# A change to a kernel

A Trainium2 kernel in raw Bass. Each change is traced through the code before it is run; then its result is given, and at the end why.

## The inputs

From the reference program:

~~~python
D_MODEL = 1024
BATCH = 1
SEQ = 256
DEPTH = 2
DEC_BATCH = 8
DEC_SEQ = 1
PAST_LEN = 2048
PAGE_SIZE = 128
D_POOL = D_MODEL // 2
N_POOL_GROUPS = 4
POOL_GROUP = D_POOL // N_POOL_GROUPS
POOL_WINDOWS = (2, 4, 8, 16)
POOL_BUF = max(POOL_WINDOWS) - 1
D_CONV = D_MODEL // 2
CONV_WIDTH = 31
CONV_BUF = CONV_WIDTH - 1
D_LRU = D_MODEL // 2
N_LRU_BLOCKS = 8
LRU_BLOCK = D_LRU // N_LRU_BLOCKS
LRU_CONV_WIDTH = 4
LRU_CONV_BUF = LRU_CONV_WIDTH - 1
LRU_C = 8.0
N_BRANCH = 3
IN_COLS = D_POOL + 2 * D_CONV + 2 * D_LRU + N_BRANCH * D_MODEL
D_FF = 2816
N_EXPERTS = 8
TOP_K = 2
D_EXPERT = 3584
N_DENSE = (DEPTH + 1) // 2
N_MOE = DEPTH // 2
ALPHA = (2.0 * DEPTH) ** 0.25
BETA = (8.0 * DEPTH) ** -0.25
LN_EPS = 1e-5
kernel_name = "hybrid_pool_conformer_rglru_decoder_step"
~~~

The reference program's inputs, by name, type and shape:

~~~text
x_prompt: float32 [1, 256, 1024]
x_sample: float32 [8, 1, 1024]
state_pool: float32 [2, 8, 15, 512]
state_conv: float32 [2, 8, 30, 512]
state_lru_conv: float32 [2, 8, 3, 512]
state_lru_h: float32 [2, 8, 512]
w_in: float32 [2, 1024, 5632]
b_gate: float32 [2, 3072]
w_pool: float32 [2, 4, 128, 128]
pool_scale: float32 [2, 512]
conv_w: float32 [2, 31, 512]
conv_b: float32 [2, 512]
conv_ln_g: float32 [2, 512]
conv_ln_b: float32 [2, 512]
lru_conv_w: float32 [2, 4, 512]
lru_conv_b: float32 [2, 512]
lru_wa: float32 [2, 8, 64, 64]
lru_ba: float32 [2, 512]
lru_wx: float32 [2, 8, 64, 64]
lru_bx: float32 [2, 512]
lru_lambda: float32 [2, 512]
w_br_pool: float32 [2, 512, 1024]
w_br_conv: float32 [2, 512, 1024]
w_br_lru: float32 [2, 512, 1024]
w_out: float32 [2, 1024, 1024]
ln1_g: float32 [2, 1024]
ln1_b: float32 [2, 1024]
ln2_g: float32 [2, 1024]
ln2_b: float32 [2, 1024]
ffn_w_gate: float32 [1, 1024, 2816]
ffn_w_up: float32 [1, 1024, 2816]
ffn_w_down: float32 [1, 2816, 1024]
moe_router: float32 [1, 1024, 8]
moe_w_gate: float32 [1, 8, 1024, 3584]
moe_w_up: float32 [1, 8, 1024, 3584]
moe_w_down: float32 [1, 8, 3584, 1024]
~~~

## The kernel

This version passes the check below. Parts that the changes do not touch are left out, as marked.

~~~python
from contextlib import ExitStack
import concourse.bass as bass
from concourse import mybir
P = 128
D = 1024
KT = D // P
TP, NS_ = 256, 8
T = TP + NS_
L = 2
C4 = 4
DB = C4 * P
CW, LW, PW = 31, 4, 16
WINDOWS = (2, 4, 8, 16)
# ... lines 14 to 21 left out
AHEAD = 5
# ... lines 23 to 27 left out
X = mybir.AxisListType.X
# ... lines 29 to 33 left out
IN_ORDER = [("glu", 2), ("val", 1), ("lru", 3), ("pool", 0), ("gelu", 4),
# ... lines 35 to 47 left out
BLOCKS = [[c for c in (b, b + 1) if c < NC] for b in range(0, NC, 2)]
# ... lines 49 to 76 left out
        for s, what in enumerate(IN_ORDER):
# ... lines 78 to 138 left out
def trunk_kernel(nc, A, O):
    place, base = psum_plan()
    order = visit_order()
    with ExitStack() as ctx:
# ... lines 143 to 153 left out
        zsq = sb("zsq", [P, KT, T])
# ... lines 155 to 157 left out
        pooled = z[:, C4:KT, :]
        win_s = sb("win_s", [P, L, C4, NS_, CW])
        pool_s = sb("pool_s", [P, L, C4, NS_, PW])
        lru_s = sb("lru_s", [P, L, C4, NS_, LW])
# ... lines 162 to 178 left out
        stat = sb("stat", [P, 3, T])
# ... lines 180 to 195 left out
        arena = sb("arena", [P, ARENA])
        at = [0]
        def carve(shape, dt=F32, start=None):
            n = 1
            for s in shape:
                n *= s
            words = n if dt == F32 else (n + 1) // 2
            o = at[0] if start is None else start
            at[0] = o + words
            assert at[0] <= ARENA
            v = arena[:, o:o + words]
            v = v.bitcast(dt)[:, 0:n] if dt != F32 else v
            if len(shape) == 2:
                v = v.rearrange("p (a b) -> p a b", a=shape[0])
            if len(shape) == 3:
                v = v.rearrange("p (a b c) -> p a b c", a=shape[0], b=shape[1])
            return v
        gates = carve([KT, T], start=0)
        glu = carve([C4, CW - 1 + TP])
        conv_at = at[0]
        conv = carve([C4, T])
        upool_at = at[0]
        upool = carve([C4, PW - 1 + TP])
# ... lines 219 to 221 left out
        ulru = carve([C4, LW - 1 + TP])
        rq = carve([C4, T], start=ulru_at)
        xc = carve([C4, T])
        ig = carve([C4, T])
        gelu = carve([C4, T])
        sg = carve([C4, T])
        a_lru = sg
        brh_at = at[0]
        brh = carve([C4, T], F16)
# ... lines 231 to 238 stand in the diff
        lru_rows = carve([L, DB])
        par_rows = carve([DB])
        pard_rows = carve([D])
        xs_rows = carve([D], start=brh_at)
# ... lines 243 to 259 left out
        gsel = carve([3, 2], F16)
        y_rows = carve([3, D], start=silu_at)
        by_count = carve([4, (NE - 1) ** 2], start=silu_at).rearrange("p a (b c) -> p a b c", b=NE - 1)
# ... lines 263 to 269 stand in the diff
        S = {n: sem(n) for n in names}
        stage_full = [sem(f"stage_full{i}") for i in range(SLOTS)]
        bank_full = [sem(f"bank_full{i}") for i in range(8)]
# ... lines 273 to 282 left out
        def read_out(eng, name):
            b, k = place[name]
            eng.wait_ge(bank_free[b], k + 1)
# ... lines 286 to 295 left out
        def vec(name, l, j):
            r = VEC_B.index(name) * L + l
            return par[:, j, r:r + 1]
        def conv_tap(l, j, k, n=1):
            r = len(VEC_B) * L + l * CW + k
            return par[:, j, r:r + n]
        def lru_tap(l, j, k, n=1):
# ... lines 303 to 315 left out
        def wh(slot, k, c0, c1, width=512):
            return w_hi[:, slot, k * width + c0:k * width + c1]
        def wl(slot, k, c0, c1, width=512):
            return w_lo[:, slot, k * width + c0:k * width + c1]
        class Steps:
            def __init__(self, eng, s):
                self.eng, self.sem, self.n = eng, s, 0
            def did(self, ins):
                self.n += 1
                ins.then_inc(self.sem, 1)
                return self.n
            def after(self, n):
                self.eng.wait_ge(self.sem, n)
            def then(self, ins):
                self.after(self.did(ins))
        def pre_piece(n):
# ... lines 332 to 334 left out
            if s < MIX:
                s, half = s // 2, s % 2
                what = IN_ORDER[s]
# ... lines 338 to 354 left out
        def visit_piece(e, m):
            kind, b, q = order[m]
# ... lines 357 to 361 left out
            width = 512 * len(BLOCKS[b])
# ... lines 363 to 370 left out
        for l in range(L):
            for s, what in enumerate(IN_ORDER):
                n = mixer_piece(l) + 2 * s
                branch = what[0] == "branch"
# ... lines 375 to 386 left out
        part_in_visit = [m for m, (kind, b, q) in enumerate(order)
                         if q < n_pieces(b) - 1 or (kind == "d" and b < NB - 1)]
        NPART = len(part_in_visit)
# ... lines 390 to 395 stand in the diff
        def _(sp):
            rows = A["x_prompt"][0].rearrange("(a p) n -> p a n", p=P)
            sp.dma_start(x_rows[:, :, 0:512], rows[:, :, 0:512]).then_inc(S["ld_x"], 16)
            sp.dma_start(xs_rows[0:NS_, :], A["x_sample"].rearrange("b s n -> (b s) n")).then_inc(S["ld_x"], 16)
            def load(src, tiles, width, slot):
                dst = stage[:, slot, 0:tiles * width].rearrange("p (k n) -> p k n", k=tiles)
                sp.dma_start(dst, src).then_inc(stage_full[slot], 16)
            def small_vectors():
                for i, name in enumerate(VEC_B):
                    sp.dma_start(par_rows[i * L:(i + 1) * L, :], A[name]).then_inc(S["ld_par"], 16)
                r = len(VEC_B) * L
                sp.dma_start(par_rows[r:r + L * CW, :], A["conv_w"].rearrange("l k n -> (l k) n")).then_inc(S["ld_par"], 16)
# ... lines 408 to 443 left out
        def _(pool):
            pool.wait_ge(S["ld_x2"], 16)
            for l in range(L):
# ... lines 447 to 454 left out
                pool.dma_start(lru_rows[24:24 + NS_, l, :], A["state_lru_h"][l]).then_inc(S["ld_state"], 16)
# ... lines 456 to 466 left out
                                       w[l].rearrange("(j h) c d -> h c j d", h=2)[h]).then_inc(S["ld_small"], 16)
            small(0)
            pool.dma_start(w_rt[:, :, :], A["moe_router"][0].rearrange("(k p) n -> p k n", p=P)
# ... lines 470 to 489 stand in the diff
                for j in range(C4):
                    src, w = upool[:, j, :], 1
                    E_ = PW - 1 + TP
                    while w < WINDOWS[j]:
                        dst = wsum[:, (w.bit_length() - 1) % 2, :]
                        lo_ = 2 * w - 1
                        own.then(G.tensor_tensor(dst[:, lo_:E_], src[:, lo_:E_], src[:, lo_ - w:E_ - w], ALU.add))
                        src, w = dst, 2 * w
                    mean = wsum[:, (w.bit_length() - 1) % 2, 0:TP]
                    own.then(G.tensor_scalar(mean, src[:, PW - 1:], 1.0 / w, None, ALU.mult))
# ... lines 500 to 511 stand in the diff
                    if j > 1:
                        pool.wait_ge(S["zadd"], q * (NSUM - 1) + j - 1)
                    G.tensor_tensor(zsqsum, zsq[:, 0, :] if j == 1 else zsqsum, zsq[:, j, :],
                                    ALU.add).then_inc(S["zadd"], 1)
                if q < 2:
                    for j in range(KT):
                        pool.wait_ge(S["nz_ready"], q * KT + j + 1)
                        nc.gpsimd.tensor_scalar(x[:, j, :], z[:, j, :], 1.0, vec_d(g, l, j), ALU.mult,
                                                ALU.add).then_inc(S["x_pool"], 1)
            for l in range(L):
                for j in range(C4):
                    read_out(pool, ("mix", l, 1, j))
# ... lines 524 to 554 stand in the diff
                if l + 1 < L:
                    filled(pool, ("pm", l, C4 - 1))
                    small(l + 1)
                read_out(pool, ("so", l))
                for dst, r0, r1 in ((O["conv_p"][l, 0], 0, 30), (O["pool_p"][l, 0], 30, 45), (O["lconv_p"][l, 0], 45, 48),
                                    (O["h_p"][l], 48, 49), (O["conv_s"][l, :, CW - 2, :], 49, 57),
                                    (O["pool_s"][l, :, PW - 2, :], 57, 65), (O["lconv_s"][l, :, LW - 2, :], 65, 73),
# ... lines 562 to 564 left out
                if l == 1:
                    pool.wait_ge(S["nz_ready"], 3 * KT)
                    for what in (yh[:, :], yl[:, :], onehot_t, gate_slot[:, :], xtl[:, 2, :], xth[:, 2, :]):
                        G.memset(what, 0.0).then_inc(S["rows_zeroed"], 1)
# ... lines 569 to 578 left out
        def _(pe):
# ... lines 580 to 586 left out
            for k in range(KT):
# ... lines 588 to 592 left out
                nc.tensor.transpose(o[:, TP:T], xs_rows[0:NS_, k * P:(k + 1) * P],
                                    ident[0:NS_, 0:NS_]).then_inc(full_of(("xT", k)), 1)
# ... lines 595 to 669 left out
            for l in range(L):
                b0 = mixer_piece(l)
                for s, what in enumerate(IN_ORDER):
                    kind = what[0]
                    if kind == "branch":
# ... lines 675 to 677 left out
                        else:
                            pe.wait_ge(S["br_ready"], (2 * l + {2: 1, 1: 2}[what[1]]) * C4)
                    for half in range(2):
# ... lines 681 to 692 left out
                        else:
# ... lines 694 to 696 left out
                            elif s == 0 and l:
                                rows_half(slot, names_, half, 512, lambda kk: pe.wait_ge(S["x_split"], KT + kk + 1))
                            elif s == 0:
                                rows_half(slot, names_, half, 512, lambda kk: read_out(pe, ("xT", kk)))
                            else:
                                rows_half(slot, names_, half, 512)
                        if s in (4, 5) and half == 0:
                            nm, w = ("ra", w_a) if s == 4 else ("ri", w_x)
# ... lines 705 to 717 stand in the diff
                    if s == 0 and l == 0:
                        params()
                    if s == 1 and l == 0:
                        states()
                    if s == 11:
                        pe.wait_ge(S["csq_done"], l + 1)
                        for nm, src in (("cmean", conv), ("csq", conv_sq)):
# ... lines 725 to 962 left out
        def _(act):
            fn = nc.scalar.activation
            def hi(n):
                tiles, width = pre_piece(n)[1:]
# ... lines 967 to 971 left out
            def norm(q, mean, l, b):
                mean_full(act, mean)
                fn(stat[:, 0, :], mean_ap(mean), ACT.Square).then_inc(S["m2_ready"], 1)
                act.wait_ge(S["var_ready"], q + 1)
                fn(stat[:, 2, :], stat[:, 1, :], ACT.Sqrt).then_inc(S["std_ready"], 1)
                if q == 2:
                    hi(PRE + AHEAD)
                for j in range(KT):
                    act.wait_ge(S["nz_ready"], q * KT + j + 1)
                    if q < 2:
                        fn(xh[:, j, :], z[:, j, :], ACT.Identity, bias=vec_d(b, l, j)).then_inc(S["x_hi"], 1)
                    else:
                        fn(x[:, j, :], z[:, j, :], ACT.Identity, bias=vec_d(b, l, j)).then_inc(S["norm_ready"], 1)
# ... lines 985 to 1032 left out
            for l in range(L):
                b0 = mixer_piece(l)
                for s, what in enumerate(IN_ORDER):
# ... lines 1036 to 1041 left out
                    kind = what[0]
                    if s == 14:
                        table(ACT.Sqrt)
                    if s in (4, 5):
                        if l:
                            act.wait_ge(S["x_pool"], 2 * KT)
                        table(ACT.Sigmoid)
                        nm, w, out = ("ra", "lru_ba", rt) if s == 4 else ("ri", "lru_bx", ig)
                        for j in range(C4):
                            n = (nm, l, j)
                            filled(act, n)
                            fn(out[:, j, :], bank(n)[:, 0:T], ACT.Sigmoid, bias=vec(w, l, j)).then_inc(free_of(n), 1)
                    if s == 4:
                        table(ACT.Gelu_apprx_tanh)
                    if s == 6:
                        for j in range(C4):
                            n = ("pm", l, j)
                            filled(act, n)
                            fn(brh[:, j, :], bank(n)[:, 0:T], ACT.Copy, scale=vec("pool_scale", l, j)
                               ).then_inc(S["bp_hi"], 1)
# ... lines 1062 to 1068 stand in the diff
                        o = bank(name)
                        if kind == "glu":
                            filled(act, name)
                            fn(sg[:, j, :], o[:, 0:T], ACT.Sigmoid, scale=1 / WS).then_inc(free_of(name), 1)
                        elif kind == "lru":
# ... lines 1074 to 1076 left out
                            fn(ulru[:, j, LW - 1:], o[:, 0:TP], ACT.Copy, scale=1 / WS)
                            fn(lru_s[:, l, j, :, LW - 1], o[:, TP:T], ACT.Copy, scale=1 / WS).then_inc(free_of(name), 1)
                        elif kind == "pool":
                            filled(act, name)
                            fn(upool[:, j, PW - 1:], o[:, 0:TP], ACT.Copy, scale=1 / WS)
                            fn(pool_s[:, l, j, :, PW - 1], o[:, TP:T], ACT.Copy, scale=1 / WS).then_inc(free_of(name), 1)
                        elif kind == "gelu":
                            filled(act, name)
                            fn(gelu[:, j, :], o[:, 0:T], ACT.Gelu_apprx_tanh, scale=1 / WS).then_inc(free_of(name), 1)
                        elif kind == "gate":
                            filled(act, name)
                            turn = {0: 0, 2: 1, 1: 2}[what[2]]
                            d = what[3] * 4 + j
                            if turn == 1:
# ... lines 1091 to 1098 stand in the diff
                        hi(b0 + 1 + AHEAD)
                        params()
                    if l == 0 and s == 1:
                        states()
# ... lines 1103 to 1114 left out
                    if s == 8:
                        act.wait_ge(S["hg_ready"], l + 1)
                        piece_done(act, b0 + 15)
                        for j in range(C4):
                            fn(brh[:, j, :], rq[:, j, :], ACT.Copy).then_inc(S["br_hi"], 1)
                    if s == 11:
                        filled(act, ("cmean", l))
                        fn(stat[:, 0, :], bank(("cmean", l))[:, 0:T], ACT.Square).then_inc(S["cm2_ready"], 1)
                        act.wait_ge(S["cvar_ready"], l + 1)
                        fn(stat[:, 2, :], stat[:, 1, :], ACT.Sqrt).then_inc(S["cstd_ready"], 1)
                        for j in range(C4):
                            act.wait_ge(S["cv_ready"], l * C4 + j + 1)
                            fn(conv_sq[:, j, :], conv[:, j, :], ACT.Silu, bias=vec("conv_ln_b", l, j),
                               scale=vec("conv_ln_g", l, j)).then_inc(S["silu_ready"], 1)
                        for j in range(C4):
                            act.wait_ge(S["silu_ready"], l * C4 + j + 1)
                            fn(brh[:, j, :], conv_sq[:, j, :], ACT.Copy).then_inc(S["br_hi"], 1)
                    if s == 13:
                        for d in range(KT):
                            act.wait_ge(S["mg_ready"], l * KT + d + 1)
# ... lines 1135 to 1140 left out
                    if kind == "out":
                        for j in range(4):
                            d = what[1] * 4 + j
                            read_out(act, ("mix", l, s, j))
                            fn(zsq[:, d, :], z[:, d, :], ACT.Square).then_inc(S["zsq_ready"], 1)
                norm(2 * l, ("mean", 2 * l), l, "ln1_b")
                if l == 0:
# ... lines 1148 to 1165 left out
                    for half in range(2):
# ... lines 1167 to 1171 left out
                        for j in range(4 * half, 4 * half + 4):
                            read_out(act, ("fd", j))
                            fn(zsq[:, j, :], z[:, j, :], ACT.Square).then_inc(S["zsq_ready"], 1)
# ... lines 1175 to 1204 left out
            def visit_done(at, m):
# ... lines 1206 to 1208 left out
                kind, b, q = order[m]
# ... lines 1210 to 1214 left out
            with act.Fori(0, nr) as r:
                for v in range(NE):
# ... lines 1217 to 1223 left out
                    for q in range(VISIT):
                        if q == 0:
                            y_hi(at)
                        kind, blk, part = order[q - 1] if q else ("", 0, 0)
# ... lines 1228 to 1232 left out
                        kind, blk, part = order[q - 2] if q > 1 else ("", 0, 0)
# ... lines 1234 to 1248 left out
            for j in range(KT):
                act.wait_ge(*in_visit(bank_free, 4 + j % 4, nv, j // 4))
                fn(zsq[:, j, :], z[:, j, :], ACT.Square).then_inc(S["zsq_ready"], 1)
# ... lines 1252 to 1262 left out
        def _(dve):
            V = nc.vector
            own = Steps(dve, S["dve"])
            def lo(n):
                tiles, width = pre_piece(n)[1:]
                sl = n % SLOTS
                dve.wait_ge(S["hi_done"], n + 1)
                V.scalar_tensor_tensor(w_lo[:, sl, 0:tiles * width], stage[:, sl, 0:tiles * width], WS,
                                       w_hi[:, sl, 0:tiles * width], ALU.mult, ALU.subtract).then_inc(S["lo_done"], 1)
            def norm(q, mean, msq, scale, l, g, bias):
                if mean[0] == "tail":
                    waits = [in_visit(bank_full, b, mean[2], 0) for b in (0, 1)]
                    read = [in_visit(bank_free, b, mean[2], 0) for b in (0, 1)]
                    mu, sq = ps[:, 0, 0:T], ps[:, 1, 0:T]
                else:
                    waits = [(full_of(n), place[n][1] + 1) for n in (mean, msq)]
                    read = [(free_of(n), place[n][1] + 1) for n in (mean, msq)]
                    mu, sq = bank(mean)[:, 0:T], bank(msq)[:, 0:T]
# ... lines 1281 to 1283 left out
                V.tensor_tensor(stat[:, 1, :], sq, stat[:, 0, :], ALU.subtract).then_inc(read[1][0], 1)
                dve.wait_ge(*read[1])
                V.tensor_scalar(stat[:, 1, :], stat[:, 1, :], 0.0, EPS * scale * scale, ALU.max,
                                ALU.add).then_inc(S["var_ready"], 1)
# ... lines 1288 to 1319 left out
            def x_lo(q, l, bias, j):
                dve.wait_ge(S["x_hi"], (q + 1) * KT + j + 1)
                V.scalar_tensor_tensor(xl[:, j, :], z[:, j, :], vec_d(bias, l, j), xh[:, j, :], ALU.add,
                                       ALU.subtract).then_inc(S["x_split"], 1)
# ... lines 1324 to 1356 left out
            for l in range(L):
                b0 = mixer_piece(l)
                tap_at = [0] * C4
                def conv_taps(k0, k1):
                    for k in range(k0, k1):
                        for j in range(DT):
                            w = conv_tap(l, j, k)
                            src = glu[:, j, k:k + TP]
                            if k == 0:
                                i = V.tensor_scalar(conv[:, j, 0:TP], src, w, vec("conv_b", l, j), ALU.mult, ALU.add)
                            else:
                                own.after(tap_at[j])
                                i = V.scalar_tensor_tensor(conv[:, j, 0:TP], src, w, conv[:, j, 0:TP],
                                                           ALU.mult, ALU.add)
                            if k == CW - 1:
# ... lines 1372 to 1379 stand in the diff
                        out = gates if done else merged
                        V.scalar_tensor_tensor(out[:, d, :], bank(name)[:, 0:T], 1 / WS, gates[:, d, :], ALU.mult,
                                               ALU.mult).then_inc(free_of(name), 1)
                        if done and d:
                            merge_sum(s, d - 1, done)
                        if then and d > 1:
                            then(d - 2)
                    if done:
                        merge_sum(s, KT - 1, done)
                    if then:
                        then(KT - 2)
                        then(KT - 1)
                def merge_sum(s, d, done):
                    read_out(dve, ("mix", l, s, d))
                    V.tensor_tensor(merged[:, d, :], merged[:, d, :], gates[:, d, :], ALU.add).then_inc(S[done], 1)
                def merged_lo(d):
                    dve.wait_ge(S["mg_hi"], l * KT + d + 1)
                    V.tensor_tensor(xl[:, d, :], merged[:, d, :], xh[:, d, :], ALU.subtract
                                    ).then_inc(S["mg_split"], 1)
                if l:
# ... lines 1400 to 1407 stand in the diff
                        for j in range(4):
                            name = ("mix", l, s, j)
                            gl = ("mix", l, 0, j)
                            read_out(dve, gl)
                            filled(dve, name)
                            o = bank(name)
                            V.scalar_tensor_tensor(glu[:, j, CW - 1:], o[:, 0:TP], 1 / WS, sg[:, j, 0:TP], ALU.mult,
# ... lines 1415 to 1422 left out
                        V.memset(ulru[:, :, 0:LW - 1], 0.0).then_inc(S["zeroed"], 1)
                        if l == 0:
                            softplus()
                    if s == 2:
                        dve.wait_ge(S["zeroed"], l + 1)
                        for k in range(LW):
                            for j in range(C4):
                                src = ulru[:, j, k:k + TP]
                                if k == 0:
                                    read_out(dve, ("mix", l, s, j))
                                    i = V.tensor_scalar(xc[:, j, 0:TP], src, lru_tap(l, j, k), vec("lru_conv_b", l, j),
                                                        ALU.mult, ALU.add)
                                else:
                                    own.after(tap_at[j])
                                    i = V.scalar_tensor_tensor(xc[:, j, 0:TP], src, lru_tap(l, j, k),
                                                               xc[:, j, 0:TP], ALU.mult, ALU.add)
                                if k == LW - 1:
# ... lines 1440 to 1445 stand in the diff
                        for j in range(C4):
                            n = ("pm", l, j)
                            dve.wait_ge(S["bp_hi"], l * C4 + j + 1)
                            V.scalar_tensor_tensor(brl[:, j, :], bank(n)[:, 0:T], vec("pool_scale", l, j),
                                                   brh[:, j, :], ALU.mult, ALU.subtract).then_inc(free_of(n), 1)
                        conv_taps(*TAPS_AT[s])
# ... lines 1452 to 1458 stand in the diff
                        own.did(V.memset(a_lru[:, :, 0:1], 0.0))
# ... lines 1460 to 1466 stand in the diff
                                                 ALU.add)
                        own.then(V.tensor_tensor(a_lru[:, :, TP:T], a_lru[:, :, TP:T], h0_s[:, l, :, :], ALU.mult))
                        V.tensor_tensor(hseq[:, :, TP:T], a_lru[:, :, TP:T], ig[:, :, TP:T],
                                        ALU.add).then_inc(S["h_ready"], 1)
                        dve.wait_ge(S["h_ready"], l + 1)
                        for j in range(C4):
                            read_out(dve, ("mix", l, 4, j))
                        V.tensor_tensor(rq, hseq, gelu, ALU.mult).then_inc(S["hg_ready"], 1)
                    if s == 8:
                        for j in range(C4):
                            dve.wait_ge(S["br_hi"], 2 * l * C4 + j + 1)
# ... lines 1478 to 1484 stand in the diff
                        filled(dve, ("csq", l))
                        dve.wait_ge(S["cm2_ready"], l + 1)
                        mu = bank(("cmean", l))[:, 0:T]
                        V.tensor_tensor(stat[:, 1, :], bank(("csq", l))[:, 0:T], stat[:, 0, :],
                                        ALU.subtract).then_inc(free_of(("csq", l)), 1)
                        read_out(dve, ("csq", l))
                        V.tensor_scalar(stat[:, 1, :], stat[:, 1, :], 0.0, EPS, ALU.max, ALU.add
                                        ).then_inc(S["cvar_ready"], 1)
                        dve.wait_ge(S["conv_done"], (l + 1) * DT)
# ... lines 1494 to 1497 left out
                        read_out(dve, ("cmean", l))
                        own.then(V.reciprocal(stat[:, 0, :], stat[:, 2, :]))
                        for j in range(C4):
                            V.tensor_tensor(conv[:, j, :], conv[:, j, :], stat[:, 0, :],
                                            ALU.mult).then_inc(S["cv_ready"], 1)
                        for j in range(C4):
                            dve.wait_ge(S["br_hi"], (2 * l + 1) * C4 + j + 1)
# ... lines 1505 to 1511 stand in the diff
                            d = what[1] * 4 + j
                            filled(dve, name)
                            if l:
                                dve.wait_ge(S["x_pool"], KT + d + 1)
                            V.scalar_tensor_tensor(z[:, d, :], x[:, d, :], WS * ALPHA, bank(name)[:, 0:T], ALU.mult,
                                                   ALU.add).then_inc(free_of(name), 1)
# ... lines 1518 to 1521 left out
                if l == 0:
                    n = MIX
                    f = 0
                    for g, nf in enumerate(FG):
# ... lines 1526 to 1535 left out
                        for j in range(nf):
                            dve.wait_ge(S["f_hi"], f + j + 1)
                            V.tensor_tensor(hdl[:, f + j, :], h_d[:, j, :], hdh[:, f + j, :],
                                            ALU.subtract).then_inc(S["f_split"], 1)
                        n += 4
                        f += nf
                    for half in range(2):
# ... lines 1543 to 1546 left out
                        for j in range(4 * half, 4 * half + 4):
                            name = ("fd", j)
                            filled(dve, name)
                            dve.wait_ge(S["x_pool"], j + 1)
                            V.scalar_tensor_tensor(z[:, j, :], x[:, j, :], WS * ALPHA, bank(name)[:, 0:T], ALU.mult,
                                                   ALU.add).then_inc(free_of(name), 1)
# ... lines 1553 to 1565 left out
            V.tensor_copy(lg[0:NS_, 2, :], bank("logits")[0:NS_, 2 * NE:3 * NE]).then_inc(free_of("logits"), 1)
# ... lines 1567 to 1578 left out
            V.tensor_tensor(route[:, 0], route[:, 2], route[:, 4], ALU.add).then_inc(S["mask_ready"], 1)
            V.tensor_tensor(route1[:, 3, :], route1[:, 0, :], route1[:, 1, :], ALU.subtract).then_inc(S["gd_ready"], 1)
            def token_lo(i):
                m = P if i < 2 else NS_
                for h in range(2):
                    name = ("xtok", i, h)
                    dve.wait_ge(S["xt_hi"], 2 * i + h + 1)
                    V.tensor_tensor(xtl[0:m, i, h * 512:(h + 1) * 512], bank(name)[0:m, :],
                                    xth[0:m, i, h * 512:(h + 1) * 512], ALU.subtract).then_inc(free_of(name), 1)
# ... lines 1588 to 1619 left out
            def sort_experts():
                m = NE - 1
                sq = [P, m, m]
# ... lines 1623 to 1637 left out
                V.tensor_scalar(visits_i[:, :], count[:, 4, 2:3], 1.0, None, ALU.add).then_inc(S["visits_ready"], 1)
# ... lines 1639 to 1676 left out
            def scatter_add(at, batch, last=False):
                for b in range(4, 8):
                    d = 4 * batch + b - 4
                    dve.wait_ge(*in_visit(bank_full, b, at, batch))
                    V.tensor_tensor(z[:, d, :], z[:, d, :], ps[:, b, 0:T], ALU.add).then_inc(bank_free[b], 1)
# ... lines 1682 to 1684 left out
            with dve.Fori(0, nr) as r:
                for v in range(NE):
                    at = (r, v)
                    cap = CAPS[v]
                    def lo_v(m):
                        n = PRE + m
                        dve.wait_ge(S["hi_done"], so_far(at, VISIT, n + 1))
                        V.scalar_tensor_tensor(w_lo[:, n % SLOTS, :], stage[:, n % SLOTS, :], WS, w_hi[:, n % SLOTS, :],
                                               ALU.mult, ALU.subtract).then_inc(S["lo_done"], 1)
                    for q in range(VISIT):
                        if q == 0:
                            y_lo(at)
                        kind, blk, part = order[q - 1] if q else ("", 0, 0)
# ... lines 1698 to 1717 left out
                        kind, blk, part = order[q - 2] if q > 1 else ("", 0, 0)
                        if kind == "u" and part == n_pieces(blk) - 1:
                            for c in BLOCKS[blk]:
                                dve.wait_ge(S["e_hi"], so_far(at, NC, c + 1))
                                V.tensor_tensor(hl[:, c % 4, 0:4 * cap], h_e[:, c % 2, 0:4 * cap],
                                                hh[:, c % 4, 0:4 * cap], ALU.subtract).then_inc(S["e_split"], 1)
# ... lines 1724 to 1754 left out
def kernel(**inputs):
# ... lines 1756 to 1760 left out
    for name in _INS:
        arrays[f"in_{name}"] = np.ascontiguousarray(inputs[name])
        ins[name] = nc.dram_tensor(f"in_{name}", arrays[f"in_{name}"].shape, F32, kind="ExternalInput").ap()
    arrays["in_consts"] = constants()
    ins["consts"] = nc.dram_tensor("in_consts", (P, C_ALL), F32, kind="ExternalInput").ap()
# ... lines 1766 to 1770 left out
~~~

## The check

Each version is built for the chip and then run in the instruction-level simulator with its race detector on. The run must end, and the outputs must be finite and agree with the reference within bounds. A version can fail by a data race, a semaphore race, a deadlock, NaN or inf, wrong values, a read of memory that it has not written, or a refusal by the build. The simulator fills memory that was never written with NaN and refuses most reads of bytes that still belong to an earlier tile.

## Change 1, to the kernel above

~~~diff
--- before.py
+++ after.py
@@ -231,8 +231,12 @@
         brl = carve([C4, T], F16)
         so = carve([C4, 81])
         so_out = carve([DB])
-        wsum = carve([2, PW - 1 + TP], start=0)
-        prod = stat[:, 2, 0:NS_ * 32].rearrange("p (b k) -> p b k", b=NS_)
+        scratch = zsq[:, :, :].rearrange("p k t -> p (k t)")
+        conv_prod = scratch[:, 0:C4 * NS_ * CW].rearrange("p (j b k) -> p j b k", j=C4, b=NS_)
+        lru_prod = scratch[:, 0:C4 * NS_ * LW].rearrange("p (j b k) -> p j b k", j=C4, b=NS_)
+        wsum_at = C4 * NS_ * CW
+        wsum = scratch[:, wsum_at:wsum_at + 2 * (PW - 1 + TP)].rearrange("p (i t) -> p i t", i=2)
+        win_sum = scratch[:, 1600:1600 + C4 * NS_].rearrange("p (j b) -> p j b", j=C4)
         x_rows = carve([2, D], start=0)
         conv_rows = carve([L, 2, DB], start=conv_at)
         pool_rows = carve([L, DB])
@@ -263,7 +267,7 @@
         ps = ctx.enter_context(nc.psum_tensor("ps", [P, 8, 512], F32))
         names = """ld_x ld_const ld_par ld_state ld_small out_dma y_out hi_done lo_done part_used
             x_hi x_split zeroed rows_zeroed dve gates_zeroed xc_ready xw_ready cw_ready cp_ready tanh_ready root_ready h_ready
-            hg_ready br_hi bp_hi br_ready pooled_ready conv_done csq_done cv_ready silu_ready merge_done
+            hg_ready br_hi bp_hi br_ready pooled_ready pw_ready conv_done csq_done cv_ready silu_ready merge_done
             mg_ready mg_hi mg_split packed zsq_ready m2_ready var_ready std_ready nz_ready norm_ready
             f_hi f_split gd_ready gs_ready mask_ready visits_ready sp_abs sp_exp sp_done x_pool zadd zsum_ready ld_x2 pool
             xt_hi order_ready caps_set onehot_ready rank_next e_hi e_split y_hi cm2_ready cvar_ready cstd_ready""".split()
@@ -390,6 +394,7 @@
         OUT_ORDER = [(h, i) for h in range(2) for i in range(3)]
         NSUM = 5
         DT = 3
+        TAPS_EARLY = 6
         GATHER_AT = VISIT - 2
         block = ctx.enter_context(nc.Block())
         @block.sync
@@ -470,20 +475,6 @@
                            ).then_inc(S["ld_small"], 16)
             own = Steps(pool, S["pool"])
             G = nc.gpsimd
-            def halve(src, w):
-                while w > 1:
-                    w //= 2
-                    own.then(G.tensor_tensor(prod[:, :, 0:w], src[:, :, 0:w], src[:, :, w:2 * w], ALU.add))
-                    src = prod
-            def window_conv(win, taps, width, out, bias, done):
-                own.then(G.memset(prod[:, :, 31:32], 0.0))
-                for j in range(C4):
-                    w = taps(l, j, 0, width).unsqueeze(1).to_broadcast([P, NS_, width])
-                    own.then(G.tensor_tensor(prod[:, :, 0:width], win[:, l, j, :, :], w, ALU.mult))
-                    halve(prod, 32 if width > 16 else width)
-                    i = G.tensor_scalar(out[:, j, TP:T], prod[:, :, 0], 1.0, vec(bias, l, j), ALU.mult, ALU.add)
-                    i.then_inc(S[done], 1)
-                    pool.wait_ge(S[done], l * C4 + j + 1)
             def pool_windows():
                 if l:
                     pool.wait_ge(S["x_pool"], 2 * KT)
@@ -500,12 +491,23 @@
                     own.then(G.tensor_tensor(pooled[:, j, 0:TP], mean, upool[:, j, PW - 1:], ALU.subtract))
                     o2 = mean[:, 0:PW]
                     own.then(G.tensor_tensor(o2, src[:, PW - 1:2 * PW - 1], inv_cnt[:, j, :], ALU.mult))
-                    own.then(G.tensor_tensor(pooled[:, j, 0:PW], o2, upool[:, j, PW - 1:2 * PW - 1], ALU.subtract))
-                    halve(pool_s[:, l, j, :, PW - w:PW], w)
-                    own.then(G.tensor_scalar(prod[:, :, 1], prod[:, :, 0], 1.0 / w, None, ALU.mult))
-                    G.tensor_tensor(pooled[:, j, TP:T], prod[:, :, 1], pool_s[:, l, j, :, PW - 1],
+                    G.tensor_tensor(pooled[:, j, 0:PW], o2, upool[:, j, PW - 1:2 * PW - 1],
                                     ALU.subtract).then_inc(S["pooled_ready"], 1)
                     pool.wait_ge(S["pooled_ready"], l * C4 + j + 1)
+            def conv_taps(k0, k1):
+                for j in range(DT, C4):
+                    for k in range(k0, k1):
+                        src, w = glu[:, j, k:k + TP], conv_tap(l, j, k)
+                        if k == 0:
+                            own.then(G.tensor_scalar(conv[:, j, 0:TP], src, w, vec("conv_b", l, j), ALU.mult, ALU.add))
+                        else:
+                            tap = stat[:, k % 2, 0:TP]
+                            own.then(G.tensor_scalar(tap, src, w, None, ALU.mult))
+                            i = G.tensor_tensor(conv[:, j, 0:TP], tap, conv[:, j, 0:TP], ALU.add)
+                            if k < CW - 1:
+                                own.then(i)
+                            else:
+                                i.then_inc(S["cp_ready"], 1)
             def norm(q, tiles, l, g):
                 for j in range(1, NSUM):
                     pool.wait_ge(S["zsq_ready"], q * KT + j + 1)
@@ -524,31 +526,17 @@
                 nc.gpsimd.tensor_copy(so[:, :, 0:30], glu[:, :, TP:TP + 30]).then_inc(S["packed"], 1)
                 nc.gpsimd.tensor_copy(so[:, :, 49:57], win_s[:, l, :, :, CW - 1]).then_inc(S["packed"], 1)
                 read_out(pool, "par512")
-                read_out(pool, ("st_lru", L - 1))
-                window_conv(win_s, conv_tap, CW, conv, "conv_b", "cw_ready")
+                conv_taps(0, TAPS_EARLY)
                 for j in range(C4):
                     read_out(pool, ("mix", l, 2, j))
                 nc.gpsimd.tensor_copy(so[:, :, 45:48], ulru[:, :, TP:TP + 3]).then_inc(S["packed"], 1)
                 nc.gpsimd.tensor_copy(so[:, :, 65:73], lru_s[:, l, :, :, LW - 1]).then_inc(S["packed"], 1)
-                window_conv(lru_s, lru_tap, LW, xc, "lru_conv_b", "xw_ready")
                 for j in range(C4):
                     read_out(pool, ("mix", l, 3, j))
                 nc.gpsimd.tensor_copy(so[:, :, 30:45], upool[:, :, TP:TP + 15]).then_inc(S["packed"], 1)
                 nc.gpsimd.tensor_copy(so[:, :, 57:65], pool_s[:, l, :, :, PW - 1]).then_inc(S["packed"], 1)
                 pool_windows()
-                for j in range(DT, C4):
-                    for k in range(CW):
-                        src, w = glu[:, j, k:k + TP], conv_tap(l, j, k)
-                        if k == 0:
-                            own.then(G.tensor_scalar(conv[:, j, 0:TP], src, w, vec("conv_b", l, j), ALU.mult, ALU.add))
-                        else:
-                            tap = stat[:, k % 2, 0:TP]
-                            own.then(G.tensor_scalar(tap, src, w, None, ALU.mult))
-                            i = G.tensor_tensor(conv[:, j, 0:TP], tap, conv[:, j, 0:TP], ALU.add)
-                            if k < CW - 1:
-                                own.then(i)
-                            else:
-                                i.then_inc(S["cp_ready"], 1)
+                conv_taps(TAPS_EARLY, CW)
                 pool.wait_ge(S["h_ready"], l + 1)
                 nc.gpsimd.tensor_copy(so[:, :, 48:49], hseq[:, :, TP - 1:TP]).then_inc(S["packed"], 1)
                 nc.gpsimd.tensor_copy(so[:, :, 73:81], hseq[:, :, TP:T]).then_inc(S["packed"], 1)
@@ -705,13 +693,14 @@
                             pe.wait_ge(S["ld_small"], 16 * (6 + 5 * l))
                             for j in range(C4):
                                 pe.wait_ge(S["xc_ready"], l * C4 + j + 1)
-                                pe.wait_ge(S["xw_ready"], l * C4 + j + 1)
+                                pe.wait_ge(S["xw_ready"], l + 1)
                                 empty(pe, (nm, l, j))
                                 mm(bank((nm, l, j))[:, 0:T], w[:, j, :], xc[:, j, :], start=True,
                                    stop=True).then_inc(full_of((nm, l, j)), 1)
                         if s == 6 and half == 0:
                             for j in range(C4):
                                 pe.wait_ge(S["pooled_ready"], l * C4 + j + 1)
+                                pe.wait_ge(S["pw_ready"], l * C4 + j + 1)
                                 empty(pe, ("pm", l, j))
                                 mm(bank(("pm", l, j))[:, 0:T], w_pool[:, j, :], pooled[:, j, :], start=True,
                                    stop=True).then_inc(full_of(("pm", l, j)), 1)
@@ -1062,7 +1051,7 @@
                     if s == 11:
                         act.wait_ge(S["conv_done"], (l + 1) * DT)
                         act.wait_ge(S["cp_ready"], (l + 1) * (C4 - DT))
-                        act.wait_ge(S["cw_ready"], (l + 1) * C4)
+                        act.wait_ge(S["cw_ready"], l + 1)
                         fn(conv_sq, conv, ACT.Square).then_inc(S["csq_done"], 1)
                     for j in range(4):
                         name = ("mix", l, s, j)
@@ -1091,8 +1080,6 @@
                                 read_out(act, ("mix", l, 7, d))
                             elif turn == 2:
                                 act.wait_ge(S["merge_done"], l * KT + d + 1)
-                            elif d == 0:
-                                act.wait_ge(S["pooled_ready"], (l + 1) * C4)
                             fn(gates[:, d, :], o[:, 0:T], ACT.Sigmoid, bias=gate_bias(l, what[2], d),
                                scale=1 / WS).then_inc(free_of(name), 1)
                     if start:
@@ -1372,8 +1359,18 @@
                                 i.then_inc(S["conv_done"], 1)
                             else:
                                 tap_at[j] = own.did(i)
-                def merge(s, done, then=None):
+                def window(win, prod, taps, width, bias, out, done):
+                    sq = [P, C4, NS_, width]
+                    own.then(V.tensor_tensor(prod, win[:, l], taps(l, slice(0, C4), 0, width).unsqueeze(2).to_broadcast(sq),
+                                             ALU.mult))
+                    own.then(V.tensor_reduce(win_sum, prod, X, ALU.add))
+                    V.tensor_tensor(out[:, :, TP:T], win_sum, vec(bias, l, slice(0, C4)).to_broadcast([P, C4, NS_]),
+                                    ALU.add).then_inc(S[done], 1)
+                    dve.wait_ge(S[done], l + 1)
+                def merge(s, done, then=None, between=None):
                     for d in range(KT):
+                        if d == 4 and between is not None:
+                            lo(between)
                         name = ("mix", l, s, d)
                         read_out(dve, ("mix", l, s - 2 + d // 4, d % 4))
                         filled(dve, name)
@@ -1400,8 +1397,9 @@
                     dve.wait_ge(S["packed"], 8 * l)
                 V.memset(glu[:, :, 0:CW - 1], 0.0)
                 for s, what in enumerate(IN_ORDER):
+                    kind = what[0]
                     lo(b0 + 2 * s + AHEAD)
-                    if s != 1 and (s, l) != (15, 0):
+                    if s != 1 and kind != "branch" and (s, l) != (15, 0):
                         lo(b0 + 2 * s + 1 + AHEAD)
                     kind = what[0]
                     if kind == "val":
@@ -1440,6 +1438,18 @@
                                     i.then_inc(S["xc_ready"], 1)
                                 else:
                                     tap_at[j] = own.did(i)
+                        window(win_s, conv_prod, conv_tap, CW, "conv_b", conv, "cw_ready")
+                        window(lru_s, lru_prod, lru_tap, LW, "lru_conv_b", xc, "xw_ready")
+                    if s == 4:
+                        if l:
+                            dve.wait_ge(S["x_pool"], 2 * KT)
+                        for j, w in enumerate(WINDOWS):
+                            read_out(dve, ("mix", l, 3, j))
+                            own.did(V.tensor_reduce(win_sum[:, j, :], pool_s[:, l, j, :, PW - w:PW], X, ALU.add))
+                        own.after(own.n)
+                        for j, w in enumerate(WINDOWS):
+                            V.scalar_tensor_tensor(pooled[:, j, TP:T], win_sum[:, j, :], 1.0 / w, pool_s[:, l, j, :, PW - 1],
+                                                   ALU.mult, ALU.subtract).then_inc(S["pw_ready"], 1)
                     if s not in (6, 10):
                         conv_taps(*TAPS_AT[s])
                     if s == 6:
@@ -1452,7 +1462,7 @@
                         dve.wait_ge(S["tanh_ready"], (l + 1) * C4)
                         dve.wait_ge(S["packed"], 8 * l + 4)
                         dve.wait_ge(S["xc_ready"], (l + 1) * C4)
-                        dve.wait_ge(S["xw_ready"], (l + 1) * C4)
+                        dve.wait_ge(S["xw_ready"], l + 1)
                         own.did(V.tensor_tensor(ig, ig, xc, ALU.mult))
                         dve.wait_ge(S["root_ready"], l + 1)
                         own.then(V.scalar_tensor_tensor(rq, a_lru, 1.0, rt, ALU.add, ALU.mult))
@@ -1460,7 +1470,7 @@
                         own.then(V.memset(rq[:, :, 0:1], 1.0))
                         own.then(V.tensor_tensor(ig, ig, rq, ALU.mult))
                     if s == 7:
-                        merge(s, None)
+                        merge(s, None, between=b0 + 2 * s + 1 + AHEAD)
                         dve.wait_ge(S["packed"], 8 * l + 6)
                         for j in range(C4):
                             V.tensor_tensor_scan(hseq[:, j, 0:TP], a_lru[:, j, 0:TP], ig[:, j, 0:TP], 0.0, ALU.mult,
@@ -1478,7 +1488,7 @@
                             V.tensor_tensor(brl[:, j, :], rq[:, j, :], brh[:, j, :],
                                             ALU.subtract).then_inc(S["br_ready"], 1)
                     if s == 10:
-                        merge(s, "merge_done")
+                        merge(s, "merge_done", between=b0 + 2 * s + 1 + AHEAD)
                         conv_taps(*TAPS_AT[s])
                     if s == 11:
                         filled(dve, ("cmean", l))
@@ -1505,7 +1515,7 @@
                             V.tensor_tensor(brl[:, j, :], conv_sq[:, j, :], brh[:, j, :],
                                             ALU.subtract).then_inc(S["br_ready"], 1)
                     if s == 13:
-                        merge(s, "mg_ready", merged_lo)
+                        merge(s, "mg_ready", merged_lo, b0 + 2 * s + 1 + AHEAD)
                     if kind == "out":
                         for j in range(4):
                             name = ("mix", l, s, j)
~~~

### Trace

**Step 1. Hunks in order.**
- Arena: `wsum` leaves arena offset 0 and `prod` leaves `stat[:, 2]`. `conv_prod`, `lru_prod`, `wsum` and `win_sum` now lie in `zsq`.
- Names: `pw_ready` is added.
- Constant: `TAPS_EARLY = 6`.
- Pool: `halve` and `window_conv` are removed. `pool_windows` loses its sample part. `conv_taps` becomes a function.
- Pool loop: `read_out(pool, ("st_lru", L - 1))` and both `window_conv` calls go. `conv_taps(0, 6)` moves ahead of the `("mix", l, 2, j)` waits, and taps 6 to 30 stay behind `pool_windows`.
- PE: `xw_ready` target becomes `l + 1`, and a `pw_ready` wait is added.
- ACT: `cw_ready` target becomes `l + 1`. The `pooled_ready` wait before `gates` goes.
- DVE: `window` is added, with two calls at s == 2. Sample pool means are added at s == 4. One `lo` moves into `merge`. The `xw_ready` target changes.

**Step 2. Does the scratch fit and stay disjoint?** `zsq` holds 8·264 = 2112 words per partition. `conv_prod` takes 4·8·31 = 992 words, 0 to 991. `lru_prod` takes 128 inside that. `wsum` takes 2·271 = 542, 992 to 1533. `win_sum` takes 1600 to 1631. DVE and Pool areas do not meet. `lru_prod` reuses `conv_prod` only after `dve.wait_ge(S[done], l + 1)`, so the overlay is ordered.

**Step 3. Is `zsq` free at those times?** At l = 0 no norm has used it. At l = 1 the previous norm is q = 1. DVE waits the full count of that norm's mean-square bank, which PE raises after its own reads of `zsq` and after waiting for Pool's `zadd`, so PE and Pool have read `zsq`. Pool holds at `x_pool` 16 before `wsum`, and those increments follow `nz_ready`, which follows the same bank. Later ACT writes `zsq` in the "out" steps after DVE frees the bank, far behind the windows, and behind PE's pooled matmuls. That closes the norms' use of `zsq`.

**Step 4. Are the DVE window operands legal?** `win[:, l]` is [128, 4, 8, 31]. The taps are [128, 4, 31], unsqueezed to [128, 4, 1, 31] and broadcast. The reduction along X gives [128, 4, 8], which is `win_sum`. The bias is [128, 4, 1] broadcast to [128, 4, 8], and the output is `out[:, :, TP:T]` of the same shape. All lie in SBUF, and each dependent pair is split by `own.then`, as the Trainium skill's Vector page demands for a same-engine read after write. The body of `lru_tap` is left out.

**Step 5. Who fills `win_s` and `lru_s` before DVE reads them?** ACT calls `states()` at l = 0, s == 1, before its s == 2 work. DVE at s == 2 executes `read_out(dve, ("mix", l, s, j))` for each j. Those counts are raised by ACT's `fn(lru_s[:, l, j, :, LW - 1], ...)`, which comes after `states()` in ACT's FIFO. The `CW - 1` column is DVE's own work at s == 1, ahead of the `zeroed` memset, and `dve.wait_ge(S["zeroed"], l + 1)` stands in s == 2. DVE is covered.

**Step 6. Counts.** `cw_ready` and `xw_ready` rise once per layer: 1, then 2. Waits at `l + 1` on PE, ACT and DVE agree. `pw_ready` rises four per layer: 1 to 4, then 5 to 8. PE waits `l * C4 + j + 1`: 1, 4, 5, 8 at the ends. `pooled_ready` still rises once per j. No wait is beyond reach.

**Step 7. Pool means on DVE.** `pool_s` column 15 is ordered by `read_out(dve, ("mix", l, 3, j))`. The four reductions finish at `own.after(own.n)`. `pooled` aliases `z[:, 4:8]`; at l = 1 the wait on `x_pool` 16 covers Pool's reads of `z`, and DVE's `x_lo` waits cover ACT's. This is ordered.

**Step 8. The dropped ACT wait before `gates`.** It held `gates`, at arena offset 0, back from the old `wsum` at offset 0. `wsum` is gone from there, and `x_rows` at the same offset is read by PE transposes before the mixer matmuls whose fill ACT awaits. The removal is harmless in the printed lines.

**Step 9. The moved `lo`.** The skip at the top applies to kind "branch". `merge` runs at s = 7, 10, 13 and issues `lo(b0 + 2 * s + 1 + AHEAD)` at d == 4. For s = 7 that is piece b0 + 20, while d = 4 needs piece b0 + 15, split long before. Order among pieces is kept and no cycle appears.

**Step 10. The removed `st_lru` wait on Pool.** The old Pool line stood before `window_conv`, and ordered two things: the reading of `win_s`, and the writing of `conv`. The first has moved to DVE. What of the second? Pool still writes `conv` there, through `conv_taps(0, TAPS_EARLY)`: `own.then(G.tensor_scalar(conv[:, j, 0:TP], src, w, vec("conv_b", l, j), ...))` with j = 3.

Who else owns those bytes? `conv_rows = carve([L, 2, DB], start=conv_at)` shares the start of `conv`. `conv_rows` spans words 0 to 2047 from `conv_at`. `conv[:, 3, 0:256]` spans 3·264 = 792 to 1047. That is row block [0, 1] columns 280 to 511 and row block [1, 0] columns 0 to 23. Pool writes all 128 partitions. These are the loaded convolution state rows.

**Step 11. What orders Pool's write after the reads of `conv_rows`?** The reads belong to `states()` on PE, called as `if s == 1 and l == 0: states()`, after the matmuls of s == 1. The `states()` body is left out, but the row buffers and the `st_lru` names place the transposes there.

Pool at l = 0 waits for: `("mix", 0, 1, j)`, raised by DVE after PE's s == 1 matmuls; and `par512`, whose name ties it to `params()`, called by PE at s == 0. Both are issued on PE before `states()`. The two `so` copies read `glu` and `win_s` column 30 and add no wait. The old second guard, `("mix", l, 2, j)`, whose PE matmuls and ACT work come behind `states()`, now stands after the early taps.

First trip: j = 3, k = 0 writes 256 words of `conv` with PE possibly still in the state transposes, or with the load of the rows still under way. Trips k = 1 to 5 rewrite the same words. Nothing printed makes Pool wait for PE's `states()`. In the version before, `st_lru` at layer 1 was that wait, and the taps came after the later waits as well.

**Step 12. Does DVE share the fault?** Its s == 2 windows and taps follow the `("mix", 0, 2, j)` waits, raised by ACT behind `states()`. It is ordered. `TAPS_AT[1]` is left out.

**Step 13. The early taps' other operands.** `stat[:, 0:2]` at l = 1 is free, since Pool has waited every `nz_ready` of q = 1. ACT's s == 11 write waits for `cp_ready`. `glu` for j = 3 is covered by the four `("mix", l, 1, j)` waits. Only `conv` is exposed.

**Step 14. Weighing.** The scratch, shapes and counts hold. The forecast is that Pool's first early tap at l = 0 meets PE's reads of `conv_rows` in the same arena words with no semaphore between. The race detector should report it on the first run; wrong values would come only second, if the overwrite won. The remaining doubt is the unseen `states()` body and the unseen place of `par512`.

Verdict before the run: it fails with a data race (chance of passing: 9 in 100).

### Result

The version failed with a data race.

~~~text
RaceCondition: Single-core race (core 0)
WRITE(arena) without proper synchronization with prior op READ(arena) which is PE instruction #235, but this WRITE is only synchronized with PE instructions through #228.
Prior Instruction I-4698 :  PE Matmult out=[dt.float32@ps_set+1776:[[4096, 128], [1, 120]]] in=[dt.float32@consts_set:[[456, 120], [1, 120]], dt.float32@arena_set+4024:[[12600, 120], [1, 128]]] start_tensor_calc=True stop_tensor_calc=True is_transpose=True tile_size=(128, 128) tile_position=(0, 0) 
Current Instruction I-3947 :  PL TensorScalarPtr wait:S[bank_free4]>=2 out=[dt.float32@arena_set+4048:[[12600, 128], [1, 256]]] in=[dt.float32@arena_set+2970:[[12600, 128], [1, 256]], dt.float32@par_set+274:[[344, 128], [1, 1]], dt.float32@par_set+260:[[344, 128], [1, 1]]] op0=AluOpType.mult reverse0=False op1=AluOpType.add reverse1=False apply_transpose=False is_tensor_scalar_addr=False is_scalar_tensor_tensor=False is_tensor_tensor_scan=False negate_second_output=False  update:S[pool]++1
~~~

## Trying a fix

Steps 10 and 11 found this. The write at `arena_set+4048` is `conv[:, 3, 0:256]`; PE #235 still reads `conv_rows` from +4024, 128 words, while Pool knows PE only through #228. Restoring the removed `st_lru` wait orders the tap and keeps it early.

~~~diff
--- before.py
+++ after.py
@@ -527,4 +527,5 @@
                 nc.gpsimd.tensor_copy(so[:, :, 49:57], win_s[:, l, :, :, CW - 1]).then_inc(S["packed"], 1)
                 read_out(pool, "par512")
+                read_out(pool, ("st_lru", L - 1))
                 conv_taps(0, TAPS_EARLY)
                 for j in range(C4):
~~~

The restored wait guarded the old `window_conv` writes to `conv`, which overlap the same rows, and that version passed. No count changes, and Pool waited at this same point before, so a new cycle is unlikely. The remaining risk is the early use of `stat[:, 0:2]` at layer 0: `softplus()` on DVE is left out and could use that scratch. Another race may also have been hidden. Passing remains more likely. Chance of passing: 79 in 100.

The patched version passed the check.

The run confirms that the restored wait clears the race and that the early taps bring no other one, the layer 0 use of `stat[:, 0:2]` included; the patched version was not run on a chip. The patch cures the fault. It holds the taps back until the bank of `("st_lru", L - 1)` is drained, and keeps them ahead of the `("mix", l, 2, j)` waits. No other printed place needs mending. The forecast's remark on `softplus()` guessed at left-out lines.

## Why change 1 failed

The rule that decides the case is in the Trainium skill's overview of the architecture: engines synchronise only through semaphores, and unsynced access to the same memory is a real hazard. In the first kernel `read_out(pool, ("st_lru", L - 1))` stood before both `window_conv` and the taps. It waits until the bank of `("st_lru", 1)` is drained. The `states()` body is not printed, so its order after the transposes cannot be read there; the pass of the patched version shows that the wait covers the reported read. A chip could transpose overwritten state rows (not run).

The trace in hindsight. The forecast was right. Steps 10 and 11 decided it: the `conv_rows` overlay, then the missing wait at the first early tap. The result settles that PE transposes read those rows and that `par512` and `("mix", 0, 1, j)` do not cover them; the message does not name `states()`, but the read fits it. The alternative of the rows' load "still under way" is not reported. Step 5's order for the `CW - 1` column of `win_s` and step 12's remark on DVE's taps rest on left-out lines; the patched version's pass reports no race there.

To carry over. When a change deletes a wait, or moves a write ahead of one, check that the write is still ordered after every earlier access to its bytes, including accesses through buffers carved over them with `start=`.
